# A change to a kernel

A Trainium2 kernel in raw Bass. Each change is traced through the code before it is run; then its result is given, and at the end why.

## The inputs

From the reference program:

~~~python
D_MODEL = 1024
BATCH = 1
SEQ = 256
DEPTH = 1
ATTN_HEADS = 8
ATTN_KV_HEADS = 2
ATTN_HEAD_DIM = 128
IDX_HEADS = 4
IDX_HEAD_DIM = 64
TOPK_MAX = 256
Q_BLOCK = 128
ROPE_THETA = 500000.0
ROPE_FRACTION = 4
SSD_EXPAND = 2
SSD_D_INNER = SSD_EXPAND * D_MODEL
SSD_HEAD_DIM = 64
SSD_HEADS = SSD_D_INNER // SSD_HEAD_DIM
SSD_GROUPS = 4
SSD_STATE = 128
SSD_CONV = 4
SSD_CHUNK = 128
SSD_CONV_CH = SSD_D_INNER + 2 * SSD_GROUPS * SSD_STATE
MEM_LEN = 256
MEM_HEADS = 4
MEM_HEAD_DIM = D_MODEL // MEM_HEADS
PEER_HEADS = 8
PEER_N_KEYS = 128
PEER_N_EXPERTS = PEER_N_KEYS * PEER_N_KEYS
PEER_KEY_DIM = 128
PEER_TOPK = 16
PEER_TOKEN_BLOCK = 128
N_BRANCHES = 2
EPS = 1e-6
IN_SPLIT_SIZES = (
    ATTN_HEADS * ATTN_HEAD_DIM,
    ATTN_KV_HEADS * ATTN_HEAD_DIM,
    ATTN_KV_HEADS * ATTN_HEAD_DIM,
    IDX_HEADS * IDX_HEAD_DIM,
    IDX_HEAD_DIM,
    IDX_HEADS,
    SSD_D_INNER,
    SSD_CONV_CH,
    SSD_HEADS,
    N_BRANCHES * D_MODEL,
)
GRID_W = 64
CTX_LEN = 256
def setup_inputs(seed=0):
    out = dict(first_inputs(seed))
    for name, value in second_inputs(seed + 1).items():
        if name != "x":
            out[name + "_2"] = value
    return out
def setup_inputs(seed=0):
    import zlib
    import numpy as np
    out = dict(_drawn_inputs(seed))
    spreads = {}
    factors = {'d_skip': 4.212,
     'ssd_norm_g': 3.249,
     'norm_cross_g': 7.531,
     'norm_mem_g': 6.914,
     'norm_ffn_g': 21.568,
     'norm_final_g': 7.733,
     'ctx_2': 47.303,
     'c_ctx_2': 30.348,
     'hg_norm_2': 11.442,
     'sgu_norm_g_2': 9.429,
     'sgu_norm_b_2': 50.197,
     'b_spatial_2': 10.561,
     'conv_b_2': 35.52,
     'norm_ffn_2': 5.251}
    for name, (base, spread) in spreads.items():
        noise = np.random.default_rng([zlib.crc32(name.encode()), seed]).standard_normal(out[name].shape)
        drawn = base * np.exp(spread * noise) if base else spread * noise
        out[name] = __import__('jax').numpy.asarray(drawn.astype(out[name].dtype))
    for name, factor in factors.items():
        out[name] = (out[name] * factor).astype(out[name].dtype)
    return out
~~~

## The kernel

This version passes the check below. Parts that the changes do not touch are left out, as marked.

~~~python
from contextlib import ExitStack
import numpy as np
import concourse.bass as bass
from concourse import mybir
P = 128
T = 256
TT = T // P
D = 1024
KC = D // P
EPS = 1e-6
TWO_PI = [6.28125, float(np.float32(2 * np.pi - 6.28125) // 2**-20 * 2**-20), 0.0]
TWO_PI[2] = float(2 * np.pi - TWO_PI[0] - TWO_PI[1])
# ... lines 13 to 15 left out
QH, KVH, DH = 8, 2, 128
# ... lines 17 to 20 left out
MH, MD = 4, 256
PH, PK, PTOP = 8, 128, 16
PSLOT = PH * PTOP
# ... lines 24 to 28 left out
U32 = mybir.dt.uint32
F32R = mybir.dt.float32r
I32 = mybir.dt.int32
ALU = mybir.AluOpType
ACT = mybir.ActivationFunctionType
# ... lines 34 to 40 stand in the diff
_n = 0
for _name, _count in SECTIONS:
    FIRST[_name] = _n
    _n += _count
RING = 4
N_RING = _n
EXP0 = FIRST["experts"]
EXPERTS = 2 * P
AFTER = EXP0 + EXPERTS
assert EXP0 % RING == 0 and EXPERTS % RING == 0 and N_RING % RING == 0
FRING = 6
# ... lines 52 to 55 left out
for _name, _w in [("ident", P), ("upto", P), ("ones", P), ("after", P), ("before", P), ("causal", P),
                  ("iota", P), ("freq", 24), ("iota16", 16)]:
# ... lines 58 to 64 left out
for _name, _w in [("g_mix", 8), ("g_cross", 8), ("g_mem", 8), ("g_ffn", 8), ("g_ssd", 16), ("conv_w", 96),
                  ("conv_b", 24), ("c2", 16), ("b_ada", 48), ("g_mix2", 8), ("g_ffn2", 8), ("taps", 198),
# ... lines 67 to 82 left out
class Banks:
    def __init__(self):
        self.fills = [0] * 8
        self.at = {}
        self.next = 0
    def job(self, *name, bank=None):
        b = self.next if bank is None else bank
        self.next = (b + 1) % 8
        self.fills[b] += 1
        self.at[name] = (b, self.fills[b])
    def loop(self, name, turns, width, banks=None):
        for j in range(width):
            self.job(name, j, bank=None if banks is None else banks[j])
        for j in range(width):
            self.fills[self.at[(name, j)][0]] += turns - 1
def plan_banks():
    B = Banks()
    B.start = {}
# ... lines 101 to 176 left out
            B.job("cw", b, t)
    for t in range(TT):
        for h in range(2):
            B.job("a3T", t, h)
    B.loop("pq", 2, 8)
# ... lines 182 to 191 stand in the diff
    for d in range(2):
        for t in range(TT):
            B.job("ce", d, t)
    for d in range(2):
        B.job("cH", d)
# ... lines 197 to 202 stand in the diff
    B.job("h0", bank=4)
    B.loop("h", 31, 4, banks=(5, 6, 7, 4))
    for u in range(3):
        B.job("he", u, bank=5 + u)
    B.next = 4
# ... lines 208 to 239 left out
    for b in range(2):
        for t in range(TT):
            B.job("w2", b, t)
# ... lines 243 to 246 left out
        for h in range(2):
            B.job("f", t, h, bank=2 * t + h)
    B.job("g0", bank=4)
    B.job("a0", bank=6)
    B.loop("ga", (FC - 2) // 2, 4, banks=(5, 7, 4, 6))
# ... lines 252 to 257 stand in the diff
    shape[axis] = n
    return ap.to_broadcast(shape)
class Count:
    def __init__(self, sem):
        self.sem, self.n = sem, 0
    def by(self, ins, n=1):
# ... lines 264 to 271 left out
def build(nc, A):
    B = plan_banks()
    with ExitStack() as ctx:
        where = {}
        def sb(name, shape, dt=F32):
            tensor = ctx.enter_context(nc.sbuf_tensor(name, shape, dt))
            where[name] = nc.sbuf_base - 4 * int(np.prod(shape[1:]))
            return tensor
        def over(name, below, offset, shape):
            return nc.alloc_sbuf_tensor_at(name, shape, F32R, offset=where[below] + 4 * offset)
        def sem(name):
            return ctx.enter_context(nc.semaphore(name))
        ps = ctx.enter_context(nc.psum_tensor("banks", [P, 8, 512], F32))
        bank_full = [sem(f"bank_full{b}") for b in range(8)]
        bank_free = [sem(f"bank_free{b}") for b in range(8)]
        ring = sb("weight_ring", [P, RING, 1024])
        w_hi = sb("weight_high", [P, 2, 1024], F32R)
        w_lo = sb("weight_rest", [P, 2, 1024], F32R)
        arena = sb("arena", [P, 32768])
        scratch = sb("scratch", [P, 2048])
        hres = sb("residual", [P, TT, D])
        actT = sb("act_feature_major", [P, KC, T])
        const = sb("const", [P, N_CONST])
# ... lines 295 to 301 stand in the diff
        gated_lo = over("gated_rest", "scratch", 1024, [P, 2, T])
        x3_hi = over("x3_high", "arena", 22528, [P, KC, T])
        x3_lo = over("x3_rest", "act_feature_major", 0, [P, KC, T])
        hidden_hi = over("hidden_high", "arena", 26624, [P, 2, T])
        hidden_lo = over("hidden_rest", "arena", 27136, [P, 2, T])
        h0 = sb("state_from_context", [P, 2, HH, P])
        mods = sb("modulation", [P, 48, 2])
        modsb = sb("modulation_sums", [P, 64])
        small = sb("small", [P, 1024])
        ring_loaded = [sem(f"ring_loaded{s}") for s in range(RING)]
        ffn_loaded = [sem(f"ffn_loaded{s}") for s in range(FRING)]
        tiles_begun = sem("tiles_begun")
# ... lines 314 to 319 left out
        out_done = sem("out_stored")
        names = """norm_sq norm_ms norm_root xn_ready act_ready rope_ready xbc_ready attn_masked attn_exp
            attn_prob dt_abs dt_l adt_ready acs_ready acs_exp seg_exp m_ready adtb_ready xdtd_ready y_ready
            mem_v merged_ready cl_ready cprob gate_sc gate_exp idx_ready onehot_ready p_ready silu_c
# ... lines 324 to 330 stand in the diff
            o, w = CONST[name]
            return const[:, o:o + w]
        def col(name):
            o, w = COLS[name]
            return cols[:, o:o + w]
# ... lines 336 to 338 left out
        def area(off, *dims):
            n = int(np.prod(dims))
            assert off + n <= 32768, (off, dims)
            v = arena[:, off:off + n]
            if len(dims) == 1:
                return v
            names_ = "abcd"[:len(dims)]
            return v.rearrange(f"p ({' '.join(names_)}) -> p {' '.join(names_)}",
                               **{k: d for k, d in zip(names_[1:], dims[1:])})
        def bank(name):
            return ps[:, B.at[name][0], :]
        def claim(name, turn=None):
            b, n = B.at[name]
            if turn is not None:
                nc.tensor.wait_ge(bank_free[b], turn + (n - 1))
            elif n > 1:
                nc.tensor.wait_ge(bank_free[b], n - 1)
            return ps[:, b, :]
        def filled(ins, name):
            ins.then_inc(bank_full[B.at[name][0]], 1)
        def arrived(eng, name, turn=None):
            b, n = B.at[name]
            eng.wait_ge(bank_full[b], n if turn is None else turn + n)
            return ps[:, b, :]
        def freed(eng, name, turn=None):
            b, n = B.at[name]
            eng.wait_ge(bank_free[b], n if turn is None else turn + n)
        def free(ins, name):
            ins.then_inc(bank_free[B.at[name][0]], 1)
# ... lines 368 to 393 left out
        MT = area(0, KC, T)
        MEMX = area(2048, TT, D)
        MKT = area(18432, KC, T)
        MV = area(20480, TT, D)
        MG = area(26624, KC, T)
        CQT = area(8192, KC, T)
        CL = area(0, 4, T)
        CPT = area(2048, 2, 4, T)
        COT = area(10240, KC, T)
        QPT = area(0, 16, T)
        SK = area(4096, TT, 16, P)
# ... lines 405 to 410 stand in the diff
        TOPIF = area(16896, 16, PTOP)
        SCV = area(17152, PH, PTOP)
# ... lines 413 to 419 stand in the diff
        CXT = area(22528, KC, T)
        CPJ = area(24576, TT, 1536)
        CLF = area(27648, TT, 1024)
        CKK = area(29696, TT, 1024)
        WT = area(0, P, T)
        FR = area(0, FRING, 1024)
# ... lines 426 to 437 left out
        OC = area(20480, TT, D)
        T512 = area(22528, 4, 512)
        GB = area(24576, 2, D)
        GBD = area(26624, 2, KC, P)
        FIN1 = area(0, D)
        R2 = area(4096, N_ROWS2)
        FIN2 = area(30720, D)
# ... lines 445 to 450 left out
        c2s = sb("silu_of_conditions", [P, KC, 2])
# ... lines 452 to 462 left out
        ident = C("ident")
        XN = scratch[:, :].rearrange("p (t d) -> p t d", t=TT)
        ONEHOT = scratch[:, :].rearrange("p (u v x n) -> p u v x n", u=2, v=4, x=2)
        GELU = scratch[:, 0:512].rearrange("p (b t) -> p b t", b=2)
        GATED = scratch[:, 1536:1792]
        CEX = CX
        KD = area(20480, 2, 512)
        KS = area(15360, HH, T)
        TOTE = modsb[:, 32:40]
        ZEROS = area(29696, 512)
        tsl = lambda t: slice(t * P, (t + 1) * P)
        hsl = lambda h: slice(h * P, (h + 1) * P)
        block = ctx.enter_context(nc.Block())
        @block.sync
        def _(sp):
            stream = A["stream"]
            for t in range(TT):
                sp.dma_start(hres[:, t, :], A["x"][0, t * P:(t + 1) * P, :]).then_inc(in_x, 16)
            sp.dma_start(const[:, :], A["const"]).then_inc(in_const, 16)
            sp.dma_start(cols[:, :], A["cols"]).then_inc(in_const, 16)
            sp.dma_start(rows[:, :], A["rows"].partition_broadcast(P)).then_inc(in_const, 16)
            sp.dma_start(small[:, 616:618].bitcast(I32), A["pos"]).then_inc(in_const, 16)
            def fetch(g, s):
                sp.dma_start(ring[:, s, :], stream[g]).then_inc(ring_loaded[s], 16)
            for s in range(RING):
                fetch(s, s)
            with sp.Fori(1, EXP0 // RING) as i:
                for s in range(RING):
# ... lines 491 to 497 stand in the diff
                    sp.wait_ge(S["lo_ready"], i * RING + (s - RING + 1))
                    fetch(i * RING + (EXP0 + s), s)
            for s in range(RING):
                sp.wait_ge(S["lo_ready"], EXPERTS + s - RING + 1)
# ... lines 502 to 508 stand in the diff
                sp.dma_start(FR[:, s, :], stream[FFN0 + s]).then_inc(ffn_loaded[s], 16)
            with sp.Fori(1, N_FFN // FRING) as i:
                for s in range(FRING):
                    sp.wait_ge(S["hi_used"], i * FRING + (EXPERTS + s - FRING + 2))
                    sp.dma_start(FR[:, s, :], stream[i * FRING + (FFN0 + s)]).then_inc(ffn_loaded[s], 16)
            for t in range(TT):
                sp.wait_ge(S["out_ready"], t + 1)
                sp.dma_start(A["out"][0, t * P:(t + 1) * P, :], XN[:, t, :]).then_inc(out_done, 16)
            sp.wait_ge(out_done, 16 * TT)
        @block.gpsimd
        def _(pool):
            arrived(pool, ("oT", 1, 1))
# ... lines 521 to 523 left out
            arrived(pool, ("co", MH - 1))
            pool.dma_start(KEYS, A["keys"]).then_inc(in_keys, 16)
            for t in range(TT):
                pool.dma_start(CX[:, t, :], A["ctx"][0, t * P:(t + 1) * P, :]).then_inc(in_ctx, 16)
# ... lines 528 to 532 left out
            arrived(pool, ("x2T", 1, 1))
# ... lines 534 to 536 left out
            def split_rest(r, turn=None):
                s, e = r % FRING, EXPERTS + r
                n = 0 if turn is None else turn * 6
                pool.wait_ge(S["hi_ready"], n + (e + 1))
                pool.wait_ge(S["hi_used"], n + e)
                nc.gpsimd.tensor_tensor(w_lo[:, e % 2, :], FR[:, s, :], w_hi[:, e % 2, :],
                                        ALU.subtract).then_inc(S["ffn_down_lo_ready"], 1)
            with pool.Fori(0, (FC - 2) // 2) as i:
# ... lines 545 to 549 left out
        def _(pe):
            begun = [False]
            def mm(out, lhsT, rhs, start=True, stop=True):
                ins = nc.tensor.matmul(out, lhsT, rhs, start=start, stop=stop, skip_group_check=True)
                if begun[0]:
# ... lines 555 to 563 stand in the diff
                b = claim(job)
                for k, src in enumerate(pairs):
                    ins = nc.tensor.transpose(b[:, k * P:(k + 1) * P], src, ident)
                filled(ins, job)
            def token_block(sec, b, name, lhs):
                banks = [claim((name, b, t)) for t in range(TT)]
                for j in range(4):
                    w = weights(FIRST[sec] + 4 * b + j)
                    for t in range(TT):
                        for k in range(2):
                            ins = mm(banks[t], lhs[:, 2 * j + k, tsl(t)], w[:, k * 512:(k + 1) * 512],
                                     start=(j == 0 and k == 0), stop=(j == 3 and k == 1))
                        if j == 3:
                            filled(ins, (name, b, t))
            def feature_tile(g, job, rhs, turn=None, chunks=KC):
                b = claim(job, turn)
                for k in range(chunks):
                    if k % KC == 0:
                        w = weights(g + k // KC, turn)
                    ins = mm(b[:, 0:T], w[:, hsl(k % KC)], rhs[:, k, :], start=(k == 0), stop=(k == chunks - 1))
                filled(ins, job)
# ... lines 585 to 588 left out
            def norm_transposes(name, src, n):
                for t in range(TT):
                    pe.wait_ge(S["xn_ready"], n * TT + t + 1)
                    for h in range(2):
                        transposes((name, t, h), [src[:, t, hsl(4 * h + k)] for k in range(4)])
# ... lines 594 to 711 left out
                feature_tile(FIRST["cross_q"] + n, ("cq", n), actT)
# ... lines 713 to 724 left out
            for t in range(TT):
                pe.wait_ge(S["cprob"], t + 1)
                for m in range(TT):
                    transposes(("cP", t, m), [CL[:, h, tsl(m)] for h in range(MH)])
# ... lines 729 to 732 left out
            for h in range(MH):
                b = claim(("co", h))
                for c in range(2):
                    for m in range(TT):
                        ins = mm(b[:, c * T:(c + 1) * T], MV[:, m, h * MD + c * P:h * MD + (c + 1) * P],
                                 CPT[:, m, h, :], start=(m == 0), stop=(m == 1))
                filled(ins, ("co", h))
            for h in range(MH):
                freed(pe, ("co", h))
            for b in range(2):
                token_block("cross_out", b, "cw", COT)
            norm_transposes("a3T", XN, 4)
            features_ready("a3T")
            with pe.Fori(0, 2) as i:
                for j in range(8):
                    feature_tile(FIRST["peer_q"] + j, ("pq", j), actT, i)
            for j in range(8):
                freed(pe, ("pq", j), 1)
            pe.wait_ge(in_keys, 16)
            for t in range(TT):
                for q in range(4):
                    b = claim(("sk", t, q))
# ... lines 755 to 779 stand in the diff
                    b = claim(("ce", d, t))
                    far = (t == 0) if d == 0 else (t == 1)
                    ins = mm(b, tri, CLF[:, t, d * 512:(d + 1) * 512], start=True, stop=not far)
                    if far:
                        ins = mm(b, C("ones"), CLF[:, 1 - t, d * 512:(d + 1) * 512], start=False, stop=True)
                    filled(ins, ("ce", d, t))
            pe.wait_ge(S["ctx_kd"], 1)
            for d in range(2):
                b = claim(("cH", d))
                for h in range(HH):
                    for t in range(TT):
                        ins = mm(b[:, hsl(h)], CKK[:, t, d * 512 + h * P:d * 512 + (h + 1) * P],
                                 CPJ[:, t, 1024 + h * P:1024 + (h + 1) * P], start=(t == 0), stop=(t == 1))
                filled(ins, ("cH", d))
            for t in range(TT):
                for h in range(2):
# ... lines 796 to 807 stand in the diff
                    filled(ins, ("w", u))
            def split_tile(e, turn, n, high, rest, rest_ready, rest_count):
                more = 0 if turn is None else turn * n
                pe.wait_ge(S["hi_ready"], more + (e + 1))
                high(w_hi[:, e % 2, :]).then_inc(S["hi_used"], 1)
                pe.wait_ge(rest_ready, rest_count)
                return rest(w_lo[:, e % 2, :])
            def split_channels(e, job, hi, lo_, turn, n, rest_ready, rest_count):
                b = claim(job, turn)
                def high(w):
                    for k in range(KC):
                        mm(b[:, 0:T], w[:, hsl(k)], hi[:, k, :], start=(k == 0), stop=False)
                        ins = mm(b[:, 0:T], w[:, hsl(k)], lo_[:, k, :], start=False, stop=False)
                    return ins
                def rest(w):
                    for k in range(KC):
                        ins = mm(b[:, 0:T], w[:, hsl(k)], hi[:, k, :], start=False, stop=(k == KC - 1))
                    return ins
                filled(split_tile(e, turn, n, high, rest, rest_ready, rest_count), job)
            def split_sums(e, name, hi, lo_, turn, n, rest_ready, rest_count, last=False):
                def high(w):
                    for t in range(TT):
                        for h in range(2):
                            o = bank((name, t, h))
                            mm(o, hi[:, tsl(t)], w[:, h * 512:(h + 1) * 512], start=False, stop=False)
                            ins = mm(o, lo_[:, tsl(t)], w[:, h * 512:(h + 1) * 512], start=False, stop=False)
# ... lines 834 to 849 left out
            pe.wait_ge(S["a3_hi_ready"], 1)
# ... lines 851 to 943 left out
            def down(r, c, par, turn=None, last=False):
                n = 0 if turn is None else turn * 2
                pe.wait_ge(S["hidden_ready"], n + (c + 1))
# ... lines 947 to 953 left out
            pe.wait_ge(S["x3_lo_ready"], 1)
# ... lines 955 to 966 left out
        def _(act):
            step = Chain(act, S["act_step"])
            def func(out, in_, f, **kw):
                return nc.scalar.activation(out, in_, f, **kw)
            def evacuate(job, out, turn=None, f=ACT.Copy, src=None, **kw):
                b = arrived(act, job, turn)
                free(func(out, b if src is None else src(b), f, **kw), job)
            def norm(n, x, junk, ready=None):
                for t in range(TT):
# ... lines 976 to 979 left out
                    func(junk(t), x(t), ACT.Square, accum_out=stat[:, 0, n, t:t + 1]).then_inc(S["norm_sq"], 1)
# ... lines 981 to 984 left out
            def quarters(b):
                return b.rearrange("p (c t) -> p c t", c=4)
            norm(0, lambda t: hres[:, t, :], lambda t: XN[:, t, :], lambda t: act.wait_ge(in_x, 16 * TT))
# ... lines 988 to 994 left out
            func(DTL, DTS, ACT.Ln, bias=1.0).then_inc(S["dt_l"], 1)
            func(NEGA, row("a_log"), ACT.Exp).then_inc(S["neg_a"], 1)
# ... lines 997 to 1016 left out
            for t in range(TT):
                act.wait_ge(S["attn_masked"], t + 1)
                for h in range(QH):
                    ins = func(LG[t][:, h, :], LG[t][:, h, :], ACT.Exp, bias=smx[:, t, 1, h:h + 1],
                               scale=DH ** -0.5, accum_out=smx[:, t, 2, h:h + 1])
# ... lines 1022 to 1028 left out
            func(DTE, DTE, ACT.Exp).then_inc(S["acs_exp"], 1)
# ... lines 1030 to 1037 left out
            for k in range(TT * SG):
                for half in range(2):
                    freed(act, ("row", k // SG, k % SG, half))
                func(EM[:, k % 2], EM[:, k % 2], ACT.Exp).then_inc(S["seg_exp"], 1)
            norm(1, lambda t: MEMX[:, t, :], lambda t: XN[:, t, :], lambda t: act.wait_ge(in_mem, 16 * TT))
            norm(2, lambda t: YT_[:, t, :], lambda t: EM[:, :, :, :].rearrange("p u h l -> p (u h l)"),
                 lambda t: act.wait_ge(S["y_ready"], t + 1))
            for n in range(8):
                evacuate(("mk", n), MKT[:, n, :], src=lambda b: b[:, 0:T])
            for b in range(2):
                for t in range(TT):
                    evacuate(("mv", b, t), MV[:, t, b * 512:(b + 1) * 512])
            norm(3, lambda t: hres[:, t, :], lambda t: XN[:, t, :], lambda t: [freed(act, ("wo", b, t)) for b in range(2)])
            for n in range(8):
                evacuate(("cq", n), CQT[:, n, :], src=lambda b: b[:, 0:T])
            for t in range(TT):
                act.wait_ge(S["cl_ready"], t + 1)
                if t == 1:
                    arrived(act, ("cP", 0, 1))
                for p in range(2):
                    b = arrived(act, ("cl", t, p))
                    for c in range(2):
                        h = 2 * p + c
                        ins = func(CL[:, h, :], b[:, c * T:(c + 1) * T], ACT.Exp, bias=smx[:, t, 1, h:h + 1],
                                   scale=MD ** -0.5, accum_out=smx[:, t, 2, h:h + 1])
                    free(ins, ("cl", t, p))
                for m in range(TT):
                    evacuate(("cP", t, m), CPT[:, m, :, tsl(t)], src=quarters)
            for h in range(MH):
                evacuate(("co", h), COT[:, 2 * h:2 * h + 2, :], src=halves)
            norm(4, lambda t: hres[:, t, :], lambda t: XN[:, t, :], lambda t: [freed(act, ("cw", b, t)) for b in range(2)])
            func(c2s[:, :, :].rearrange("p k c -> p (k c)"), col("c2"), ACT.Silu).then_inc(S["silu_c"], 1)
            with act.Fori(0, 2) as i:
                for j in range(8):
                    evacuate(("pq", j), QPT[:, i * 8 + j, :], i, src=lambda b: b[:, 0:T])
# ... lines 1073 to 1083 stand in the diff
            act.wait_ge(S["ctx_abs"], 1)
            step(func(CLF, CLF, ACT.Exp, scale=-1.0))
            func(CLF, CLF, ACT.Ln, bias=1.0).then_inc(S["ctx_l"], 1)
            act.wait_ge(S["ctx_nk"], 1)
            func(CKK, CKK, ACT.Exp, scale=-1.0).then_inc(S["ctx_k"], 1)
            for d in range(2):
                for t in range(TT):
                    evacuate(("ce", d, t), CEX[:, t, d * 512:(d + 1) * 512], f=ACT.Exp)
            for d in range(2):
                evacuate(("cH", d), h0[:, d], src=quarters)
            def split_high(e, turn=None, n=8, rests=None):
                i_ = 0 if turn is None else turn
                if e < EXPERTS:
                    src, loaded, fills = ring[:, e % RING, :], ring_loaded[e % RING], (EXP0 + e) // RING + 1
                    per = 32
                else:
                    r = e - EXPERTS
                    src, loaded, fills = FR[:, r % FRING, :], ffn_loaded[r % FRING], r // FRING + 1
                    per = 16
                act.wait_ge(loaded, i_ * per + 16 * fills)
                if e > 1:
# ... lines 1105 to 1121 stand in the diff
                b = arrived(act, job, turn)
                act.wait_ge(S["p_ready"], (0 if turn is None else turn * 4) + a)
                free(func(GELU[:, a % 2, :], b[:, 0:T], ACT.Gelu), job)
                split_high(e, turn)
                if e + 1 < EXPERTS:
                    split_high(e + 1, turn)
            with act.Fori(0, 31) as i:
# ... lines 1129 to 1132 left out
            for t in range(TT):
                for h in range(2):
                    evacuate(("y", t, h), hres[:, t, h * 512:(h + 1) * 512])
            for t in range(TT):
                freed(act, ("y", t, 1))
            norm(6, lambda t: hres[:, t, :], lambda t: XN[:, t, :], lambda t: act.wait_ge(S["p_ready"], P))
            norm(7, lambda t: hres[:, t, :], lambda t: XN[:, t, :], lambda t: act.wait_ge(S["x2_ready"], 2))
            for b in range(3):
                for t in range(TT):
                    evacuate(("p", b, t), PJ[:, t, b * 512:(b + 1) * 512])
            for b in (3, 4):
                for t in range(TT):
                    evacuate(("p", b, t), PJ[:, t, b * 512:(b + 1) * 512], f=ACT.Silu)
            for b in (5, 6):
                for t in range(TT):
                    evacuate(("p", b, t), PJ[:, t, b * 512:(b + 1) * 512], f=ACT.Gelu)
            act.wait_ge(S["g_abs"], 1)
            step(func(LF, LF, ACT.Exp, scale=-1.0))
            func(LF, LF, ACT.Ln, bias=1.0).then_inc(S["g_l"], 1)
            act.wait_ge(S["g_nk"], 1)
            func(K2, K2, ACT.Exp, scale=-1.0).then_inc(S["g_k"], 1)
# ... lines 1154 to 1177 left out
            norm(8, lambda t: hres[:, t, :], lambda t: XN[:, t, :], lambda t: act.wait_ge(S["x3_ready"], 4))
# ... lines 1179 to 1181 left out
            func(x3_hi[:, :, :], actT[:, :, :], ACT.Copy).then_inc(S["x3_hi_ready"], 1)
# ... lines 1183 to 1202 left out
            norm(9, lambda t: hres[:, t, :], lambda t: XN[:, t, :], lambda t: act.wait_ge(S["x4_ready"], 4))
        @block.vector
        def _(dve):
            V = nc.vector
            step = Chain(dve, S["dve_step"])
            ts, tt, stt, cp = V.tensor_scalar, V.tensor_tensor, V.scalar_tensor_tensor, V.tensor_copy
            def signal(ins, name, wait=None):
                ins.then_inc(S[name], 1)
                if wait is not None:
                    dve.wait_ge(S[name], wait)
            def scale_rows(n, width, x, out, gain=None):
                dve.wait_ge(S["norm_sq"], 2 * n + 2)
                signal(ts(stat[:, 1, n, :], stat[:, 0, n, :], 1.0 / width, EPS, ALU.mult, ALU.add), "norm_ms")
                dve.wait_ge(S["norm_root"], n + 1)
                step(V.reciprocal(stat[:, 3, n, :], stat[:, 2, n, :]))
                for t in range(TT):
                    signal(ts(out(t), x(t), stat[:, 3, n, t:t + 1], None, ALU.mult), "xn_ready")
# ... lines 1220 to 1295 left out
            for t in range(TT):
# ... lines 1297 to 1304 left out
                for n in range(TOPK // 8):
                    src = sc if n == 0 else left
# ... lines 1307 to 1427 left out
            def top16(groups, src, work, val, idx):
# ... lines 1429 to 1436 left out
                for g in groups:
                    ins = V.max(val(g)[:, 8:16], work(g))
                step(ins)
                for g in groups:
                    ins = V.max_index(idx(g)[:, 8:16], val(g)[:, 8:16], work(g))
# ... lines 1442 to 1450 left out
            def best_pairs(t):
                v = TOPV.rearrange("p (h x) k -> p h x k", x=2)
                step(tt(CAND.rearrange("p h (i j) -> p h i j", j=PTOP), bc(v[:, :, 0, :], 3, PTOP),
                        bc(v[:, :, 1, :], 2, PTOP), ALU.add))
                top16(range(PH), lambda g: CAND[:, g, :], lambda g: CAND2[:, g, :], lambda g: SCV[:, g, :],
                      lambda g: sciu[:, g, :])
                flat = sciu.rearrange("p h k -> p (h k)")
                ts(ciau[:, 0, :], flat, 4, None, ALU.logical_shift_right)
                ts(ciau[:, 1, :], flat, 15, None, ALU.bitwise_and)
                step(cp(TOPIF, idxu))
                step(cp(CIAF, ciau))
                num = TOPIF.rearrange("p (h x) k -> p h x k", x=2)
                oh4 = OH.rearrange("p (h k j) -> p h k j", h=PH, k=PTOP)
                oh3 = OH.rearrange("p (s j) -> p s j", j=PTOP)
# ... lines 1465 to 1489 stand in the diff
                signal(stt(lf, f, -1.0, f, ALU.mult, ALU.max), names[0])
                dve.wait_ge(S[names[1]], 1)
                signal(stt(nk, f, 0.0, lf, ALU.max, ALU.add), names[2])
                signal(stt(lf, f, 0.0, lf, ALU.min, ALU.subtract), names[3], 1)
            for b in range(3):
                for t in range(TT):
                    freed(dve, ("cp", b, t))
            gate_logs(CPJ[:, :, 0:1024], CLF, CKK, ("ctx_abs", "ctx_l", "ctx_nk", "ctx_f"))
            dve.wait_ge(S["ctx_k"], 1)
            for d in range(2):
                for t in range(TT):
                    freed(dve, ("ce", d, t))
# ... lines 1502 to 1512 stand in the diff
                for u in range(2):
# ... lines 1514 to 1520 stand in the diff
                i_ = 0 if turn is None else turn
                src = ring[:, e % RING, :] if e < EXPERTS else FR[:, (e - EXPERTS) % FRING, :]
                dve.wait_ge(S["hi_ready"], i_ * n + (e + 1))
                if e > 1:
                    dve.wait_ge(S["hi_used"], i_ * n + e)
                tt(w_lo[:, e % 2, :], src, w_hi[:, e % 2, :], ALU.subtract).then_inc(S[ready], 1)
# ... lines 1527 to 1533 left out
            for e in range(2):
                split_rest(e, "lo_ready")
# ... lines 1536 to 1538 left out
            def gate_row(a, turn=None):
                n = 0 if turn is None else turn * 4
                row_ = WT[:, a, :] if turn is None else WT[:, turn * 4 + a, :]
                split_product(GATED, gated_hi[:, a % 2, :], gated_lo[:, a % 2, :], GELU[:, a % 2, :], row_,
                              S["gated_made"], n * 2 + (2 * a + 2), "p_ready")
            gate_row(0)
            split_rest(2, "lo_ready")
            with dve.Fori(0, 31) as i:
# ... lines 1547 to 1652 left out
            tt(x3_lo[:, :, :], actT[:, :, :], x3_hi[:, :, :], ALU.subtract).then_inc(S["x3_lo_ready"], 1)
# ... lines 1654 to 1670 left out
            def hidden_channels(value_job, c, par, turn=None):
# ... lines 1672 to 1677 left out
                tt(hidden_lo[:, par, :], HF, hidden_hi[:, par, :], ALU.subtract).then_inc(S["hidden_ready"], 1)
# ... lines 1679 to 1700 left out
def token_tiles(w):
    n = w.shape[1] // 512
    return w.reshape(4, 2, P, n, 512).transpose(3, 0, 2, 1, 4).reshape(4 * n, P, 1024)
def feature_tiles(w):
    n = w.shape[1] // P
    return w.reshape(KC, P, n, P).transpose(2, 1, 0, 3).reshape(n, P, 1024)
# ... lines 1707 to 1730 left out
        up = pos >= mid
        span[:, 0, m] = np.where(up, (u >= mid) & (u <= pos), (u > pos) & (u < mid))
        span[:, 1, m] = np.where(up, (u >= mid) & (u < pos), (u >= pos) & (u < mid))
        same = s // (2 * w) == t // (2 * w)
# ... lines 1735 to 1739 left out
def kernel(**inputs):
# ... lines 1741 to 1746 left out
    tok = np.concatenate([q, k, iq, ik, v, iw, dt, np.zeros((D, 2048 - 1892), np.float32)], axis=1)
    ws = a["w_ssd_branch"][0]
    wa, ws0, ws1 = feature_tiles(a["w_attn_branch"][0]), feature_tiles(ws[:1024]), feature_tiles(ws[1024:])
    merge = np.stack([wa, ws0, ws1], axis=1).reshape(24, P, 1024)
    kv = a["w_cross_kv"][0]
    w2 = a["w_in_2"][0]
    ut = a["peer_u"][0].reshape(P, P, KC, P).transpose(0, 3, 2, 1).reshape(P, P, 1024)
    vt = a["peer_v"][0].reshape(P, P, 1024)
# ... lines 1755 to 1764 stand in the diff
    stream = np.concatenate(parts, axis=0)
    assert stream.shape[0] == N_RING + N_FFN
    cols = np.zeros((P, N_COLS), np.float32)
    pc = chunk_columns
    conv = a["conv_w"][0][:, 0, :].T.reshape(24, P, 4).transpose(1, 0, 2).reshape(P, 96)
    taps = a["conv_w_2"][0].reshape(9, FC, P).transpose(2, 1, 0).reshape(P, 198)
    cc = np.stack([pc(a["c_2"][0]), pc(a["c_ctx_2"])], axis=2).reshape(P, 16)
    for name, val in [("g_mix", pc(a["norm_mix_g"][0])), ("g_cross", pc(a["norm_cross_g"][0])),
                      ("g_mem", pc(a["norm_mem_g"][0])), ("g_ffn", pc(a["norm_ffn_g"][0])),
                      ("g_ssd", pc(a["ssd_norm_g"][0])), ("conv_w", conv), ("conv_b", pc(a["conv_b"][0])),
                      ("c2", cc), ("b_ada", pc(a["b_ada_2"][0])), ("g_mix2", pc(a["norm_mix_2"][0])),
                      ("g_ffn2", pc(a["norm_ffn_2"][0])), ("taps", taps), ("fconv_b", pc(a["conv_b_2"][0])),
# ... lines 1777 to 1780 left out
    arrays = {
        "stream": stream, "x": a["x"], "mem": a["mem"], "ctx": a["ctx_2"], "const": const, "cols": cols,
# ... lines 1783 to 1797 left out
~~~

## The check

Each version is built for the chip and then run in the instruction-level simulator with its race detector on. The run must end, and the outputs must be finite and agree with the reference within bounds. A version can fail by a data race, a semaphore race, a deadlock, NaN or inf, wrong values, a read of memory that it has not written, or a refusal by the build. The simulator fills memory that was never written with NaN and refuses most reads of bytes that still belong to an earlier tile.

## Change 1, to the kernel above

~~~diff
--- before.py
+++ after.py
@@ -34,7 +34,8 @@
 AX = mybir.AxisListType
 SECTIONS = [
     ("in_tok", 16), ("in_xbc", 24), ("in_z", 16), ("in_gate", 16), ("mem_k", 8), ("mem_v", 8), ("merge", 24),
-    ("w_out", 8), ("cross_q", 8), ("cross_out", 8), ("peer_q", 16), ("ada", 48), ("ctx", 12),
+    ("w_out", 8), ("cross_q", 8), ("cross_out", 8), ("peer_q", 16), ("ada0", 16), ("ctx", 12),
+    ("ada1", 32),
     ("experts", 2 * P), ("in2", 28), ("out2", 8),
 ]
 FIRST = {}
@@ -182,10 +183,11 @@
     for t in range(TT):
         for q in range(4):
             B.job("sk", t, q)
-    B.loop("ada", 3, 2)
     for t in range(TT):
         for h in range(2):
             B.job("cT", t, h)
+    free_banks = [(B.next + n) % 8 for n in range(4)]
+    B.loop("ad0", 1, 8, banks=2 * free_banks)
     for b in range(3):
         for t in range(TT):
             B.job("cp", b, t)
@@ -197,6 +199,7 @@
     for t in range(TT):
         for h in range(2):
             B.job("y", t, h, bank=2 * t + h)
+    B.loop("ad1", 2, 8, banks=(4, 5, 6, 7, 4, 5, 6, 7))
     for t in range(TT):
         B.job("eTr", t, bank=6 + t)
     B.loop("w", T // 8, 2, banks=(4, 5))
@@ -252,6 +255,8 @@
     B.job("ge", bank=5)
     B.job("ae", bank=7)
     return B
+ADA_ORDER = [(0, 0), (1, 0), (0, 1), (2, 0), (1, 1), (3, 0), (2, 1), (3, 1)]
+ADA_JOB = {jk: n for n, jk in enumerate(ADA_ORDER)}
 def bc(ap, axis, n):
     ap = ap.unsqueeze(axis)
     shape = list(ap.shape)
@@ -295,7 +300,7 @@
         cols = sb("cols", [P, N_COLS])
         rows = sb("rows", [P, N_ROWS])
         stat = sb("stat", [P, 4, 10, TT])
-        slots = sb("expert_slots", [P, 3, T])
+        slots = sb("expert_slots", [P, 4, T])
         a3_hi = over("a3_high", "residual", 0, [P, KC, T])
         a3_lo = over("a3_rest", "act_feature_major", 0, [P, KC, T])
         gated_hi = over("gated_high", "scratch", 512, [P, 2, T])
@@ -324,7 +329,7 @@
             ctx_abs ctx_l ctx_nk ctx_f ctx_k ctx_kd rope_arg rope_sin x2_ready g_abs g_l g_nk g_logf g_k
             g_kd g_H z_made o_ms o_root v_ready oc_ready gdiag x3_ready ffn_conv ffn_gelu x4_ready
             out_ready act_step dve_step zeros_ready neg_a y_seeded a3_hi_ready a3_lo_ready x3_hi_ready
-            x3_lo_ready hi_ready hi_used lo_ready ffn_lo_ready ffn_down_lo_ready gated_made hidden_ready
+            x3_lo_ready hi_ready hi_used lo_ready ffn_lo_ready ffn_down_lo_ready column_ready square_made slots_negated gated_made hidden_ready
             hidden_made""".split()
         S = {n: sem(n) for n in names}
         def C(name):
@@ -405,6 +410,7 @@
         SK2 = area(8192, 16, P)
         CAND = area(10240, PH, 256)
         CAND2 = area(12288, PH, 256)
+        ADA = small[0:2, :].rearrange("p (b n) -> p b n", b=2)
         OH = area(14336, 2048)
         TOPV = area(16384, 16, PTOP)
         TOPI = area(16640, 16, PTOP)
@@ -413,7 +419,7 @@
         SCI = area(17280, PH, PTOP)
         CIA = area(17408, 2, P)
         CIAF = area(17664, 2, P)
-        EAB = area(17920, 3, P)
+        EAB = area(31744, TT, 3, P)
         SMX = area(18304, 8)
         KEYS = area(18432, 16, P)
         CX = area(20480, TT, D)
@@ -491,7 +497,10 @@
                     sp.wait_ge(tiles_begun, i * RING + (s - RING + 2))
                     fetch(i * RING + s, s)
             for s in range(RING):
-                sp.wait_ge(tiles_begun, EXP0 + s - RING + 2)
+                if s < RING - 1:
+                    sp.wait_ge(tiles_begun, EXP0 + s - RING + 2)
+                else:
+                    freed(sp, ("ad1", ADA_JOB[3, 1]), 2)
                 fetch(EXP0 + s, s)
             with sp.Fori(1, EXPERTS // RING) as i:
                 for s in range(RING):
@@ -502,7 +511,7 @@
                 fetch(AFTER + s, s)
             with sp.Fori(1, (N_RING - AFTER) // RING) as i:
                 for s in range(RING):
-                    sp.wait_ge(tiles_begun, i * RING + (EXP0 + 1 + s - RING + 2))
+                    sp.wait_ge(tiles_begun, i * RING + (EXP0 + s - RING + 2))
                     fetch(i * RING + (AFTER + s), s)
             sp.wait_ge(S["v_ready"], 1)
             for s in range(FRING):
@@ -555,9 +564,9 @@
                     ins.then_inc(tiles_begun, 1)
                     begun[0] = False
                 return ins
-            def weights(g, turn=None):
+            def weights(g, turn=None, per=8):
                 s, n = g % RING, g // RING
-                pe.wait_ge(ring_loaded[s], 16 * (n + 1) if turn is None else turn * 32 + 16 * (n + 1))
+                pe.wait_ge(ring_loaded[s], 16 * (n + 1) if turn is None else turn * (16 * per // RING) + 16 * (n + 1))
                 begun[0] = True
                 return ring[:, s, :]
             def transposes(job, pairs):
@@ -755,25 +764,34 @@
                     for j in range(4):
                         ins = mm(b[:, hsl(j)], QPT[:, 4 * q + j, tsl(t)], KEYS[:, 4 * q + j, :])
                     filled(ins, ("sk", t, q))
+            norm_transposes("cT", XN, 5)
+            fills = lambda turn: None if turn is None else turn * 2
+            def modulation(name, turn=None):
+                def rows_(j):
+                    b = claim((name, ADA_JOB[j, 0]), fills(turn))
+                    for m in range(4):
+                        w = weights(FIRST[name.replace("ad", "ada")] + 4 * j + m, turn, 16)
+                        for k in range(2):
+                            ins = mm(b[0:2, :], c2s[:, 2 * m + k, :], w[:, k * 512:(k + 1) * 512],
+                                     start=(m == 0 and k == 0), stop=(m == 3 and k == 1))
+                    filled(ins, (name, ADA_JOB[j, 0]))
+                def turned(j):
+                    freed(pe, (name, ADA_JOB[j, 0]), fills(turn))
+                    b = claim((name, ADA_JOB[j, 1]), fills(turn))
+                    for k in range(4):
+                        ins = mm(b[:, 2 * k:2 * k + 2], ADA[:, j % 2, hsl(k)], ident[0:2, 0:2])
+                    filled(ins, (name, ADA_JOB[j, 1]))
+                rows_(0)
+                for j in range(1, 4):
+                    rows_(j)
+                    turned(j - 1)
+                turned(3)
             pe.wait_ge(S["silu_c"], 1)
-            with pe.Fori(0, 3) as i:
-                for u in range(2):
-                    b = claim(("ada", u), i)
-                    for j in range(8):
-                        s = (FIRST["ada"] + 8 * u + j) % RING
-                        n = (FIRST["ada"] + 8 * u + j) // RING
-                        pe.wait_ge(ring_loaded[s], i * 64 + 16 * (n + 1))
-                        begun[0] = True
-                        for k in range(KC):
-                            ins = mm(b[:, 2 * j:2 * j + 2], ring[:, s, hsl(k)], c2s[:, k, :],
-                                     start=(k == 0), stop=(k == KC - 1))
-                    filled(ins, ("ada", u))
-            norm_transposes("cT", XN, 5)
+            modulation("ad0")
             pe.wait_ge(S["act_ready"], 4)
             for b in range(3):
                 token_block("ctx", b, "cp", CXT)
             pe.wait_ge(S["ctx_f"], 1)
-            begun[0] = True
             for d in range(2):
                 tri = C("after") if d == 0 else C("before")
                 for t in range(TT):
@@ -796,12 +814,16 @@
                     b = claim(("y", t, h))
                     ins = mm(b, ident, hres[:, t, h * 512:(h + 1) * 512], start=True, stop=False)
             ins.then_inc(S["y_seeded"], 1)
+            with pe.Fori(0, 2) as i:
+                modulation("ad1", i)
             for t in range(TT):
                 pe.wait_ge(S["idx_ready"], t + 1)
-                transposes(("eTr", t), [EAB[:, x, :] for x in range(3)])
+                transposes(("eTr", t), [EAB[:, t, x, :] for x in range(3)])
             with pe.Fori(0, T // 8) as i:
                 for u in range(2):
                     pe.wait_ge(S["onehot_ready"], i * 2 + (u + 1))
+                    if u == 0:
+                        pe.wait_ge(S["column_ready"], i + 1)
                     b = claim(("w", u), i)
                     for v in range(4):
                         ins = mm(b[:, hsl(v)], ONEHOT[:, u, v, 1, :], ONEHOT[:, u, v, 0, :])
@@ -1073,11 +1095,16 @@
             for t in range(TT):
                 for q in range(4):
                     evacuate(("sk", t, q), SK[:, t, 4 * q:4 * q + 4, :], src=quarters)
-            with act.Fori(0, 3) as i:
-                for u in range(2):
-                    evacuate(("ada", u), mods[:, bass.ds(i * 16 + 8 * u, 8), :], i,
-                             src=lambda b: b[:, 0:16].rearrange("p (n c) -> p n c", c=2))
             norm(5, lambda t: CX[:, t, :], lambda t: XN[:, t, :], lambda t: act.wait_ge(in_ctx, 16 * TT))
+            def modulation(name, turn=None):
+                twice = None if turn is None else turn * 2
+                for n, (j, turned) in enumerate(ADA_ORDER):
+                    if turned:
+                        at = mods[:, 4 * j:4 * j + 4, :] if turn is None else mods[:, bass.ds(turn * 16 + (16 + 4 * j), 4), :]
+                        evacuate((name, n), at, twice, src=lambda b: b[:, 0:8].rearrange("p (n c) -> p n c", c=2))
+                    else:
+                        evacuate((name, n), ADA[:, j % 2, :], twice, src=lambda b: b[0:2, :])
+            modulation("ad0")
             for b in range(3):
                 for t in range(TT):
                     evacuate(("cp", b, t), CPJ[:, t, b * 512:(b + 1) * 512])
@@ -1105,17 +1132,37 @@
                     act.wait_ge(S["hi_used"], i_ * n + (e - 1))
                     act.wait_ge(*(rests or (S["lo_ready"], i_ * 8 + (e - 1))))
                 func(w_hi[:, e % 2, :], src, ACT.Copy).then_inc(S["hi_ready"], 1)
-            act.wait_ge(S["y_seeded"], 1)
-            func(a3_hi[:, :, :], actT[:, :, :], ACT.Copy).then_inc(S["a3_hi_ready"], 1)
+            for t in range(TT):
+                if t == 1:
+                    act.wait_ge(S["y_seeded"], 1)
+                    func(a3_hi[:, :, :], actT[:, :, :], ACT.Copy).then_inc(S["a3_hi_ready"], 1)
+                    with act.Fori(0, 2) as i:
+                        modulation("ad1", i)
+                act.wait_ge(S["gate_sc"], t + 1)
+                func(EAB[:, t, 2, :], EAB[:, t, 2, :], ACT.Exp).then_inc(S["gate_exp"], 1)
+            for t in range(TT):
+                evacuate(("eTr", t), slots[:, 0:3, tsl(t)], src=lambda b: b[:, 0:384].rearrange("p (x n) -> p x n", x=3))
+            act.wait_ge(S["slots_negated"], 1)
+            def columns(turn):
+                for v in range(4):
+                    ins = func(ONEHOT[:, 0, v, 1, :], C("iota"), ACT.Square,
+                               bias=slots[:, 3, bass.ds(turn * 8 + v, 1)])
+                ins.then_inc(S["square_made"], 1)
+                act.wait_ge(S["square_made"], turn + 1)
+                func(ONEHOT[:, 0, :, 1, :], ONEHOT[:, 0, :, 1, :], ACT.Relu, scale=-1.0,
+                     bias=1.0).then_inc(S["column_ready"], 1)
+            def dense(turn):
+                for u in range(2):
+                    evacuate(("w", u), WT[:, :, bass.ds(turn * 8 + 4 * u, 4)].rearrange("p n v -> p v n"), turn,
+                             src=quarters)
+            columns(0)
             split_high(0)
             split_high(1)
-            for t in range(TT):
-                act.wait_ge(S["gate_sc"], t + 1)
-                func(EAB[:, 2, :], EAB[:, 2, :], ACT.Exp).then_inc(S["gate_exp"], 1)
-                evacuate(("eTr", t), slots[:, :, tsl(t)], src=lambda b: b[:, 0:384].rearrange("p (x n) -> p x n", x=3))
-            with act.Fori(0, T // 8) as i:
-                for u in range(2):
-                    evacuate(("w", u), WT[:, :, bass.ds(i * 8 + 4 * u, 4)].rearrange("p n v -> p v n"), i, src=quarters)
+            with act.Fori(0, T // 8 - 1) as i:
+                arrived(act, ("w", 0), i)
+                columns(i + 1)
+                dense(i)
+            dense(T // 8 - 1)
             func(GELU[:, 0, :], arrived(act, ("h0",))[:, 0:T], ACT.Gelu).then_inc(bank_free[4], 1)
             split_high(2)
             def expert_row(a, e, job, turn=None):
@@ -1465,25 +1512,22 @@
                 for x in range(2):
                     step(tt(oh3, bc(CIAF[:, x, :], 2, PTOP), bc(C("iota16"), 1, P), ALU.is_equal))
                     step(tt(oh4, oh4, bc(num[:, :, x, :], 2, PTOP), ALU.mult))
-                    step(V.tensor_reduce(EAB[:, x, :], oh3, AX.X, ALU.add))
+                    step(V.tensor_reduce(EAB[:, t, x, :], oh3, AX.X, ALU.add))
             def gates(t):
-                g3 = EAB[:, 2, :].rearrange("p (h k) -> p h k", h=PH)
+                g3 = EAB[:, t, 2, :].rearrange("p (h k) -> p h k", h=PH)
                 signal(tt(g3, SCV, bc(SCV[:, :, 0], 2, PTOP), ALU.subtract), "gate_sc")
                 dve.wait_ge(S["gate_exp"], t + 1)
                 step(V.tensor_reduce(SMX, g3, AX.X, ALU.add))
                 step(V.reciprocal(SMX, SMX))
                 signal(tt(g3, g3, bc(SMX, 2, PTOP), ALU.mult), "idx_ready")
+            scale_rows(5, D, lambda t: CX[:, t, :], lambda t: XN[:, t, :])
             best_keys(0)
-            for u in range(2):
-                freed(dve, ("ada", u), 2)
-            step(tt(mods[:, :, :], mods[:, :, :], bc(col("b_ada"), 2, 2), ALU.add))
+            freed(dve, ("ad0", ADA_JOB[3, 1]))
+            step(tt(mods[:, 0:16, :], mods[:, 0:16, :], bc(col("b_ada")[:, 0:16], 2, 2), ALU.add))
             stt(modsb[:, 0:8], mods[:, 8:16, 0], 1.0, col("g_mix2"), ALU.add, ALU.mult)
             stt(modsb[:, 8:16], mods[:, 8:16, 1], 1.0, col("g_mix2"), ALU.add, ALU.mult)
-            stt(modsb[:, 16:24], mods[:, 32:40, 0], 1.0, col("g_ffn2"), ALU.add, ALU.mult)
-            cp(modsb[:, 24:32], mods[:, 24:32, 0])
             cp(modsb[:, 40:48], mods[:, 0:8, 0])
             step(cp(modsb[:, 48:56], mods[:, 0:8, 1]))
-            scale_rows(5, D, lambda t: CX[:, t, :], lambda t: XN[:, t, :])
             features("cT", CXT, modsb[:, 8:16], modsb[:, 48:56])
             best_pairs(0)
             def gate_logs(f, lf, nk, names):
@@ -1502,11 +1546,15 @@
             signal(tt(CKK, CKK, CEX, ALU.mult), "ctx_kd")
             gates(0)
             best_keys(1)
-            arrived(dve, ("eTr", 0))
             best_pairs(1)
             gates(1)
+            freed(dve, ("ad1", ADA_JOB[3, 1]), 2)
+            step(tt(mods[:, 16:48, :], mods[:, 16:48, :], bc(col("b_ada")[:, 16:48], 2, 2), ALU.add))
+            stt(modsb[:, 16:24], mods[:, 32:40, 0], 1.0, col("g_ffn2"), ALU.add, ALU.mult)
+            cp(modsb[:, 24:32], mods[:, 24:32, 0])
             for t in range(TT):
                 freed(dve, ("eTr", t))
+            ts(slots[:, 3, :], slots[:, 1, :], -1.0, None, ALU.mult).then_inc(S["slots_negated"], 1)
             dve.wait_ge(S["a3_hi_ready"], 1)
             tt(a3_lo[:, :, :], actT[:, :, :], a3_hi[:, :, :], ALU.subtract).then_inc(S["a3_lo_ready"], 1)
             with dve.Fori(0, T // 8) as i:
@@ -1514,7 +1562,8 @@
                     dve.wait_ge(bank_full[B.at[("w", u)][0]], i + (B.at[("w", u)][1] - 1))
                     for v in range(4):
                         s = lambda x: slots[:, x, bass.ds(i * 8 + (4 * u + v), 1)]
-                        ts(ONEHOT[:, u, v, 1, :], C("iota"), s(1), None, ALU.is_equal)
+                        if u == 1:
+                            ts(ONEHOT[:, u, v, 1, :], C("iota"), s(1), None, ALU.is_equal)
                         ins = ts(ONEHOT[:, u, v, 0, :], C("iota"), s(0), s(2), ALU.is_equal, ALU.mult)
                     ins.then_inc(S["onehot_ready"], 1)
             def split_rest(e, ready, turn=None, n=8):
@@ -1755,10 +1804,11 @@
     up = a["w_up_2"][0]
     gt, at = feature_tiles(up[:, FF:]), feature_tiles(up[:, :FF])
     dn = a["w_down_2"][0].reshape(FC, P, 1024)
+    ada = token_tiles(a["w_ada_2"][0])
     parts = [token_tiles(tok), feature_tiles(xbc), token_tiles(z), feature_tiles(gate), feature_tiles(kv[:, :1024]),
              token_tiles(kv[:, 1024:]), merge, token_tiles(a["w_out"][0]), feature_tiles(a["w_cross_q"][0]),
-             token_tiles(a["w_cross_out"][0]), feature_tiles(a["w_peer_q"][0]), feature_tiles(a["w_ada_2"][0]),
-             token_tiles(w2[:, :1536]),
+             token_tiles(a["w_cross_out"][0]), feature_tiles(a["w_peer_q"][0]), ada[:16],
+             token_tiles(w2[:, :1536]), ada[16:],
              ut[0:1], np.stack([ut[1:], vt[:-1]], axis=1).reshape(254, P, 1024), vt[-1:],
              token_tiles(w2), token_tiles(a["w_out_2"][0]),
              gt[0:1], at[0:1], np.stack([gt[1:], at[1:], dn[:-1]], axis=1).reshape(63, P, 1024), dn[-1:]]
~~~

### Trace

1. The diff in order.
   - SECTIONS splits "ada" 48 into "ada0" 16 and "ada1" 32, with "ctx" between them.
   - `plan_banks` places "ad0" after "cT" on four banks used twice, and "ad1" after "y" on banks 4 to 7 used twice.
   - ADA_ORDER and ADA_JOB are new.
   - `slots` grows from 3 to 4 planes, and three semaphores are added.
   - ADA is a view of `small[0:2, :]`. EAB moves to 31744 with a TT axis.
   - sp changes the waits for tile EXP0+3 and for the tiles from AFTER+4 on.
   - PE gets `modulation`, and the extra `begun[0] = True` goes.
   - ACT evacuates the modulation, moves EAB's Exp, and makes one-hot columns for u=0.
   - DVE moves `scale_rows(5)`, splits the mods sums, and writes `slots[:, 3]`.
   - The host stream is reordered with `token_tiles`.

2. Section numbers. The sections through peer_q sum to 152. Then ada0 is 152..167, ctx 168..179, ada1 180..211, and EXP0=212, as before. A turn of ad1 takes 16 tiles, a multiple of 4, so the slots in the loop stay static. The host `parts` has ada[:16], ctx, ada[16:] in the same order. This closes.

3. Does the tile arithmetic match? `token_tiles` gives tile 4*block+m, whose half k holds rows (2m+k)*128+p. PE uses `c2s[:, 2 * m + k, :]` as [128,2] against 512 columns, giving `b[0:2, :]`. `turned` multiplies ADA [2,128] by `ident[0:2, 0:2]`, so b[p,2k+c]=ADA[c,128k+p]. Evacuating 8 columns as (n c) fills mods 4j..4j+3. In ad1, turn 1, j=3 lands at 16+16+12=44..47, the end of 48. Both operands start at partition 0. The values are right.

4. Bank counts. For ad1, let bank 7 have f earlier fills. Jobs 3 and 7 get n=f+1 and f+2, and the loop adds 2, so turn 1 needs +2. `fills(turn)` and `twice` are turn*2. Job 7 ends at f+4, and `freed(..., 2)` waits for f+2+2. For ad0, turn is None, and a second-use claim waits for n-1. PE's order is rows0, rows1, turned0, rows2, turned1, rows3, turned2, turned3, which equals ADA_ORDER. The plan's order sk, cT, ad0, cp and y, ad1, eTr, w equals PE's order. y holds banks 0..3, untouched by ad1. Consistent.

5. Can ADA be overwritten before PE reads it? ACT writes ADA0 at job 0, ADA1 at job 1, then waits for turned(0)'s fill at job 2 before writing ADA0 at job 3. Job 4 precedes the ADA1 write of job 5. On turn 1, job 0 follows job 6 and job 1 follows job 7. PE reads after `freed(pe, (name, ADA_JOB[j, 0]), ...)`. Both directions are held by waits. The other users of partitions 0 and 1 of `small` are in left-out lines. The visible `pos` load is from the start of the kernel, and the later TOPI, SCI, CIA and SMX views are in the arena.

6. Ring loads and tiles_begun. `weights(..., 16)` gives 64 per turn: 16 tiles over 4 slots, times 16. Default per=8 gives 32, as before. Each tile sets `begun` once and its first matmul increments, while `turned` calls mm with begun false. Total is 212. sp for s=2 waits for 212, which is reached. For s=3, 213 would never come in time, but the wait is replaced by ad1's last free, which follows every read of tile 211. After the experts, tile AFTER+4i+s needs tile AFTER+4i+s-4 finished: 212+4i+s-4+2, the new constant with the extra increment gone. For i=1, s=0 that is 214, the begin of AFTER+1. No slot is refilled early.

7. Does moving `scale_rows(5)` or the ACT order deadlock? ACT does sk, norm(5), ad0. DVE answers norm(5) before `best_keys(0)`. PE's cT transposes get xn_ready, then ad0 runs with ACT. DVE then meets `freed(dve, ("ad0", ...))` and features cT, which gives act_ready for cp. Next, ACT does the Exp for t=0 on gate_sc 1, then y_seeded, a3_hi and ad1. PE issues y and ad1 without waiting for DVE's gates(1). Then gate_sc 2, gate_exp 2, idx_ready 2, both eTr, DVE's `slots_negated`, and ACT's columns(0). The chain has no cycle.

8. EAB. 31744+2*3*128=32512 fits in 32768, and CKK ends at exactly 31744. Two planes make the removed `arrived(dve, ("eTr", 0))` unnecessary, since t=1 writes other bytes. WT covers this range too, but `dense` writes it only after a w fill, which follows both eTr transposes on PE.

9. One-hot on ACT. With slots[3]=-slots[1], Square gives (n-s)^2 and Relu(1-that) gives 1 at equality, 0 elsewhere; the values are small integers. Relu waits for square_made turn+1. Turn 0: PE waits for column_ready 1 and onehot_ready 1. ACT then waits for w0's fill before columns(1) overwrites u=0's x=1 plane. Middle, i=15: columns(16) indexes 128+v. Last loop trip, i=30: columns(31) uses 248..251, then dense(30), and dense(31) writes 248..255. DVE writes x=0 of u=0 and both planes of u=1, waiting for the earlier w fill, so the writers are disjoint. PE for turn i+1 needs column i+1 and bank 4 freed by dense(i), both supplied in that order. ACT's first write to scratch follows slots_negated, which follows DVE's cT features and thus PE's reads of XN.

10. DVE sums. mods 0:16 is added before modsb 0:16, 40:48 and 48:56 are formed; these read mods 0:16 only. mods 16:48 waits for ad1's last free. modsb 16:32 has no step after it, but slots_negated is on a later DVE instruction, and its chain through ACT, PE and bank_full returns to DVE before the later use. Is `slots[:, 3]` read before it is written? ACT waits for slots_negated 1. Closed.

11. Operands. ACT reads PSUM and writes SBUF fp32. The bias is a [P,1] column, and bias=1.0 as an immediate is already used with Ln. The Trainium skill's ScalarE: Activation LUTs page describes func(scale*x+bias), and lists relu among the filler functions of every set. The growth is 1 KiB per partition in `slots`, and the total cannot be formed because N_ROWS and N_CONST are left out.

12. Weighing. Nothing printed fails. The riskiest new access is sp's refill of slot 3 with tile 215, closed by `freed(sp, ("ad1", ADA_JOB[3, 1]), 2)`; next is ACT's rewriting of the one-hot plane, closed by `arrived(act, ("w", 0), i)`. What remains open is an unseen view on `small` and the SBUF total. The forecast is a pass.

Verdict before the run: it passes the check (chance of passing: 80 in 100).

### Result

The version passed the check.

## Why change 1 passed

A near version failed with a data race:

~~~text
RaceCondition: Single-core race (core 0)
WRITE(weight_ring) without proper synchronization with prior op WRITE(weight_ring) that updates ring_loaded0 to 1888, but this WRITE only waited on ring_loaded0 >= 1872. Both are SDMA packets (numbered per (queue, engine) ring, over the whole run, in the order their producers registered them): prior is packets on HWDGE queue of SP (qSPDynamicHW) engines 0,1,2,3,4,5,6,7,8,9,10,11,12,13,14,15 (#474 on engine 0); current is packets on HWDGE queue of SP (qSPDynamicHW) engines 0,1,2,3,4,5,6,7,8,9,10,11,12,13,14,15 (#478 on engine 0): same ring (engine 0), but no packet from #474 up to (not includin [cut]
[cut]
~~~

From that version to this one:

~~~diff
--- before.py
+++ after.py
@@ -498,5 +498,8 @@
                     fetch(i * RING + s, s)
             for s in range(RING):
-                sp.wait_ge(tiles_begun, EXP0 + s - RING + 2)
+                if s < RING - 1:
+                    sp.wait_ge(tiles_begun, EXP0 + s - RING + 2)
+                else:
+                    freed(sp, ("ad1", ADA_JOB[3, 1]), 2)
                 fetch(EXP0 + s, s)
             with sp.Fori(1, EXPERTS // RING) as i:
@@ -509,5 +512,5 @@
             with sp.Fori(1, (N_RING - AFTER) // RING) as i:
                 for s in range(RING):
-                    sp.wait_ge(tiles_begun, i * RING + (EXP0 + 1 + s - RING + 2))
+                    sp.wait_ge(tiles_begun, i * RING + (EXP0 + s - RING + 2))
                     fetch(i * RING + (AFTER + s), s)
             sp.wait_ge(S["v_ready"], 1)
@@ -814,5 +817,4 @@
             with pe.Fori(0, 2) as i:
                 modulation("ad1", i)
-            begun[0] = True
             for t in range(TT):
                 pe.wait_ge(S["idx_ready"], t + 1)
~~~

The easiest place to break is the `tiles_begun` count that guards the ring after the experts. `mm` attaches its increment to the first matmul after `begun[0]` becomes true. The near version set `begun[0] = True` before the eTr transposes. `transposes` calls `nc.tensor.transpose` and not `mm`, so the flag lasted until the first `w` matmul inside `pe.Fori(0, T // 8)`. That body is emitted once and runs 32 times, so one intended increment became 32: 212 + 32 = 244.

The wait before tile AFTER+4 = 472 was 4 + 212 + 1 - 4 + 2 = 215, already met. The message agrees: 1888 = 16 × 118 is slot 0's 118th fill, tile AFTER = 468. The next write to slot 0 was ordered only after 1872, the 117th.

Here that line is gone and the count is 212 after the last ada1 tile. `i * RING + (EXP0 + s - RING + 2)` gives 214, met only when PE begins tile 469, after the matmuls of 468. Tile EXP0+3 would need 213, which no longer arrives before the experts. `freed(sp, ("ad1", ADA_JOB[3, 1]), 2)` replaces that wait and follows the last read of tile 211. The rule comes from the code, and the message confirms it.

On a chip. No chip run of this version is shown, and a pass in the simulator leaves that open.

The trace in hindsight. The forecast was right. Step 6 decided it: counts 212 and 214, and the slot 3 refill held by ad1's last free. It noted that the extra increment is gone, but did not say that such an increment would land inside the `w` loop and repeat. Step 5 left the unseen users of `small` open, and step 11 left the SBUF total open. The passing build settles the total, and the passing run shows no conflict on `small` in the simulator.

To carry over. When a Python flag attaches the next matmul's semaphore increment, find the instruction that actually consumes it. If that lies inside a `Fori` body, count the increment once per trip and recompute every later wait on that semaphore.
